# A change to a kernel

A Trainium2 kernel in raw Bass. Each change is traced through the code before it is run; then its result is given, and at the end why.

## The inputs

From the reference program:

~~~python
D_MODEL = 2048
BATCH = 1
SEQ = 256
DEPTH = 2
DEC_BATCH = 8
DEC_SEQ = 4
PAST_LEN = 1024
PAGE_SIZE = 128
N_A_LAYERS = (DEPTH + 1) // 2
N_C_LAYERS = DEPTH // 2
CONV_W = 4
GDN_HEADS = 8
GDN_DK = 128
GDN_DV = 128
GDN_QK = GDN_HEADS * GDN_DK
GDN_WIDTH = GDN_HEADS * GDN_DV
GDN_QKV = 2 * GDN_QK + GDN_WIDTH
GDN_CHUNK = 64
LRU_WIDTH = D_MODEL // 2
LRU_BLOCKS = 8
LRU_BW = LRU_WIDTH // LRU_BLOCKS
LRU_C = 8.0
IN_A = GDN_QKV + GDN_WIDTH + 2 * GDN_HEADS + 2 * LRU_WIDTH
MIX_A = GDN_WIDTH + LRU_WIDTH
MLA_HEADS = 16
Q_LORA = 512
KV_LORA = 512
QK_NOPE = 128
QK_ROPE = 64
V_HEAD = 128
IN_C = Q_LORA + KV_LORA + QK_ROPE
MLA_SCALE = (QK_NOPE + QK_ROPE) ** -0.5
ROPE_BASE = 10000.0
Q_BLOCK = 128
D_FF = 4 * D_MODEL
PLE_DIM = 256
EPS = 1e-6
kernel_name = 'hybrid_gdn_rglru_mla_decoder_step'
~~~

## The kernel

This version passes the check below. Parts that the changes do not touch are left out, as marked.

~~~python
import numpy as np
from contextlib import ExitStack
import concourse.bass as bass
from concourse import mybir
F32 = mybir.dt.float32
F32R = mybir.dt.float32r
I32 = mybir.dt.int32
ALU = mybir.AluOpType
ACT = mybir.ActivationFunctionType
AX = mybir.AxisListType
ds = bass.ds
D_MODEL, SEQ, BS, TS = 2048, 256, 8, 4
NS = BS * TS
NT = SEQ + NS
DEPTH, PLE = 2, 256
HG, DK = 8, 128
QKV, LRU = 3 * HG * DK, 1024
KT = D_MODEL // 128
HM, NOPE, ROPE, VH = 16, 128, 64, 128
QLORA, KVLORA = 512, 512
DFF = 8192
NPG, PAGE = 8, 128
PAST = NPG * PAGE
EPS = 1e-6
MLA_SCALE = (NOPE + ROPE) ** -0.5
CHUNK = 128
LEVELS = 7
PRE = 3 + SEQ + BS * (3 + TS)
PADS = PRE - BS * 7
C_MIX, C_FFN, C_FIN, C_CONV = 0, 32, 64, 80
C_LCONV = C_CONV + 96
C_LB, C_BA, C_BI, C_LAM = C_LCONV + 32, C_LCONV + 40, C_LCONV + 48, C_LCONV + 56
C_GN, C_QN, C_H0 = C_LCONV + 64, C_LCONV + 65, C_LCONV + 73
NPAR = C_H0 + 64
S_QKV = 0
S_Z = S_QKV + 24
S_BA = S_Z + 8
S_LX = S_BA + 2
S_LY = S_LX + 8
S_OUT = S_LY + 8
# ... lines 41 to 43 left out
S_INC = S_GATE0 + 16
S_KPE = S_INC + 8
S_UQ = S_KPE + 2
S_UKV = S_UQ + 8
S_OV = S_UKV + 8
S_WO = S_OV + 4
# ... lines 50 to 52 left out
S_END = S_GATE1 + 16
def constants():
# ... lines 55 to 66 left out
    own = np.zeros((128, BS), f)
# ... lines 68 to 81 left out
    pos = np.concatenate([np.arange(SEQ), np.tile(PAST + np.arange(TS), BS)]).astype(f)
# ... lines 83 to 93 left out
STEPS = {
# ... lines 95 to 101 left out
def bases():
    base = {}
    for steps in STEPS.values():
        total = 0
        for step in steps.split():
            name, _, count = step.partition(":")
            base[name] = total
            total += int(count or 1)
    return base
BASE = bases()
class Own:
    def __init__(self, eng, sem):
        self.eng, self.sem, self.n, self.turns = eng, sem, 0, []
    def after(self, ins):
        ins.then_inc(self.sem, 1)
        self.n += 1
        value = self.n
        for t, per in self.turns:
            value = value + t * per
        self.eng.wait_ge(self.sem, value)
    def loop(self, count, per, body, first=0):
        n0 = self.n
        with self.eng.Fori(first, count) as t:
            if per:
                self.turns.append((t, per))
                self.n = n0 - first * per
            body(t)
            if per:
                self.turns.pop()
                assert self.n - (n0 - first * per) == per, (self.n - n0 + first * per, per)
        self.n = n0 + (count - first) * per
class Row:
    def __init__(self, nc, start):
        self.nc, self.at = nc, start
    def next(self, name, shape):
        t = self.nc.alloc_sbuf_tensor_at(name, [128] + shape, F32, offset=self.at)
        self.at += 4 * int(np.prod(shape))
        return t
class Memory:
    pass
def semaphores(nc, ctx, m):
    def sem(name):
        return ctx.enter_context(nc.semaphore(name))
    def sems(names):
        return [sem(name) for name in names.split()]
# ... lines 147 to 156 left out
    m.r_inv, m.r_ready, m.pre_ready, m.pre_saved, m.hist_in, m.conv_done = sems(
        "r_inv r_ready pre_ready pre_saved hist_in conv_done")
    m.conv_act, m.z_raw, m.z_act, m.ly_raw, m.ly_act, m.gate_mm = sems(
        "conv_act z_raw z_act ly_raw ly_act gate_mm")
# ... lines 161 to 190 left out
    m.identr_set = m.lam_ln = m.lat_done = m.lroot_done = m.l2_sq = m.l2_rt = m.beta_e = m.a_ln = \
        m.eg_done = m.kde_done = m.on_sq = m.on_rt = m.c_sq = m.c_rt = m.cqh_done = m.ckh_done = m.ckn_done = m.ach_done \
        = m.atth_done = sem("act_steps")
# ... lines 194 to 205 left out
def memory(nc, ctx):
# ... lines 207 to 209 left out
    def at(name, offset, shape, dt=F32):
        return nc.alloc_sbuf_tensor_at(name, [128] + shape, dt, offset=offset)
    K = 1024
# ... lines 213 to 219 left out
    R = KT * T1
# ... lines 221 to 229 left out
    m.par = at("par", o + 1536, [320])
# ... lines 231 to 242 left out
    m.conv = at("conv", o, [3 * HG, NT])
# ... lines 244 to 250 left out
    m.xb = at("xb", o, [8, NT])
# ... lines 252 to 255 left out
    m.pre = at("pre", oB + 8 * T1, [2, 2, PRE])
    m.acc = at("acc", oBl, [2, 2, PRE])
# ... lines 258 to 349 left out
    m.ps = ctx.enter_context(nc.psum_tensor("ps", [128, 8, 512], F32))
# ... lines 351 to 364 left out
def ring(S, i):
    return (S + i) % 4
def sync_program(sp, m, a):
    def load(S, i, it, src, view=None):
        j = ring(S, i)
        if not (isinstance(it, int) and S + i + 4 * it < 4):
            sp.wait_ge(m.split_done, it * 4 + (S + i - 3))
        dst = m.W[:, j, :].rearrange("p (k n) -> p k n", k=8) if view is None else view(m.W[:, j, :])
        sp.dma_start(dst, src).then_inc(m.w_full[j], 16)
    def k16(S, w, col0, count, it0=0, rows=None, first=0):
        wv = w.rearrange("(k p) n -> p k n", p=128)
        def turn(t):
            for i in range(4):
                r = slice(8 * (i % 2), 8 * (i % 2) + 8) if rows is None else ds(rows + 8 * (i % 2), 8)
                load(S, i, it0 + t, wv[:, r, ds(t * 512 + (col0 + 256 * (i // 2)), 256)])
        for t in range(first):
            turn(t)
        with sp.Fori(first, count) as t:
            turn(t)
    def small(dst, src, s):
        sp.dma_start(dst, src).then_inc(s, 16)
    small(m.ident[:], a["ident"], m.l_id)
    small(m.prow[0:32, 0, :], a["norm_mix_g"].rearrange("l (k p) -> (l k) p", p=128), m.l_par)
# ... lines 388 to 407 left out
    k16(S_QKV, w, 0, 6, first=1)
# ... lines 409 to 425 left out
    def gates(t):
        for u in range(2):
            if not isinstance(t, int):
                sp.wait_ge(m.gate_mm, 2 * t + (u - 1))
            sp.dma_start(m.gw[:, u, 0, :], a["lru_wa"][0, ds(2 * t + u, 1), :, :].rearrange("k p n -> (k p) n")
                         ).then_inc(m.gw_full[u], 16)
            sp.dma_start(m.gw[:, u, 1, :], a["lru_wi"][0, ds(2 * t + u, 1), :, :].rearrange("k p n -> (k p) n")
                         ).then_inc(m.gw_full[u], 16)
    sp.wait_ge(m.conv_act, 16)
    gates(0)
    small(m.cst0[:], a["cst0"], m.l_c0)
# ... lines 437 to 544 left out
def tensor_program(pe, m):
# ... lines 546 to 548 left out
    TOK = ((0, 128, 0), (128, 128, 1), (256, NS, 2))
    def products(out, wh, wl, xh, xl, start, stop):
        mm(out, wh, xh, start, False)
        mm(out, wh, xl, False, False)
        return mm(out, wl, xh, False, stop)
    def slot_parts(S, i, k):
        j = ring(S, i) % 2
        n = 2048 // k
        return m.Wh[:, j, :].rearrange("p (k n) -> p k n", n=n), m.Wl[:, j, :].rearrange("p (k n) -> p k n", n=n)
    def k16(S, it, Xh, Xl, x_ready, X0, norm=None):
        for u in range(2):
            b = 2 * ((S // 2 + u) % 2)
            for half in range(2):
                i = 2 * u + half
                wh, wl = slot_parts(S, i, 8)
                pe.wait_ge(m.split_done, it * 4 + (S + i + 1))
                for k in range(8):
                    kt = 8 * half + k
                    if kt % 2 == 0 and x_ready is not None:
                        pe.wait_ge(x_ready, X0 + (kt // 2 + 1))
                    if norm is not None and u == 0 and kt == 5:
                        norm_sum(norm)
                    for n in range(2):
                        last = products(ps[:, b + n, 0:NT], wh[:, k, 128 * n:128 * n + 128],
                                        wl[:, k, 128 * n:128 * n + 128], m_x(Xh, kt), m_x(Xl, kt), kt == 0, kt == 15)
                last.then_inc(m.slot_used, 1)
    def m_x(X, kt):
        return X[:, kt, :]
    def one_tile(S, Xh, Xl, x_ready, X0, width, cols):
        b = 2 * (S // 2 % 2)
        for half in range(2):
# ... lines 580 to 582 left out
            for k in range(8):
                kt = 8 * half + k
                if kt % 2 == 0 and x_ready is not None:
                    pe.wait_ge(x_ready, X0 + (kt // 2 + 1))
                last = products(ps[0:cols, b, 0:NT], wh[:, k, 0:cols], wl[:, k, 0:cols], m_x(Xh, kt), m_x(Xl, kt),
                                kt == 0, kt == 15)
            last.then_inc(m.slot_used, 1)
    def norm_sum(n):
        pe.wait_ge(m.ss_done, 8 * n + 8)
        if n:
            pe.wait_ge(m.r_inv, n)
        mm(ps[:, 7, 0:NT], m.ones[:], m.ssacc[:, 0, :], True, False)
        mm(ps[:, 7, 0:NT], m.ones[:], m.ssacc[:, 1, :], False, True).then_inc(m.ss_mm, 1)
# ... lines 596 to 599 left out
        last = tr(ps[:, 4, at:at + rows], m.prow[0:rows, g, :], rows)
# ... lines 601 to 614 left out
        last = tr(ps[:, 5 + k // 16, 24 * (k % 16):24 * (k % 16) + 24], m.hrow[0:24, 128 * k:128 * k + 128], 24)
# ... lines 616 to 618 left out
    A, B = (m.Ah, m.Al), (m.Bh, m.Bl)
    k16(S_QKV, 0, *A, m.fl_done, 0, norm=0)
    with pe.Fori(1, 6) as t:
        k16(S_QKV, t, *A, None, 0)
    with pe.Fori(0, 2) as t:
        k16(S_Z, t, *A, None, 0)
    one_tile(S_BA, *A, None, 0, 64, 40)
    for S in (S_LX, S_LY):
        with pe.Fori(0, 2) as t:
            k16(S, t, *A, None, 0)
# ... lines 629 to 635 left out
    pe.wait_ge(m.csr_done, BASE["csr_done"] + 2)
    pe.wait_ge(m.conv_act, 16)
    def gates(t):
        for u in range(2):
            pe.wait_ge(m.gw_full[u], 32 * t + 32)
            if not isinstance(t, int):
                pe.wait_ge(m.gate_act, 2 * t + (u - 1))
            for g in range(2):
                last = mm(ps[:, 4 + 2 * u + g, 0:NT], m.gw[:, u, g, :], m.xb[:, ds(2 * t + u, 1), :], True, True)
            last.then_inc(m.gate_mm, 1)
    gates(0)
# ... lines 647 to 651 left out
    sel = m.cst0[:, NC0 - NT - 4 * HG:NC0 - NT]
    def head_sums(count):
        for h in range(count):
            last = mm(ps[0:16, 5, 0:NT], sel[:, 15 - h:31 - h], m.sqg[:, h, :], h == 0, h == count - 1)
        return last
    def to_all(row, h):
        n = row.shape[0]
        return mm(ps[:, h % 8, 0:NT], m.ident[0:n, h:h + 1].to_broadcast([n, 128]), row, True, True)
# ... lines 660 to 762 left out
        last = to_all(m.rs16[0:8, :], h)
# ... lines 764 to 768 left out
    def mlp(layer, S, S_P, S_G, X, Y, X0, U0):
# ... lines 770 to 787 left out
        for i in range(2):
            wh, wl = slot_parts(S_P, i, 2)
            pe.wait_ge(m.split_done, S_P + i + 1)
            for n in range(4):
# ... lines 792 to 795 left out
                for o in range(2):
                    c0 = 256 * n + 128 * o
                    for k in range(2):
                        last = products(ps[:, b + o, 0:NT], wh[:, k, c0:c0 + 128], wl[:, k, c0:c0 + 128],
                                        m.pTh[:, k, :], m.pTl[:, k, :], k == 0, k == 1)
                last.then_inc(m.slot_used if n == 3 else m.ple_mm, 1)
        pe.wait_ge(m.ple_ev, 8 * layer + 8)
        with pe.Fori(0, 4) as t:
# ... lines 804 to 815 left out
    ROT = m.cst1[:, NC1 - 128:NC1]
# ... lines 817 to 824 left out
        last = tr(ps[0:n, 7, 64 * c:64 * c + 64], m.kpe[0:64, c0:c0 + n], 64)
# ... lines 826 to 841 left out
        last = mm(ps[:, k, 0:NT], ROT, m.qp[:, k, :], True, True)
# ... lines 843 to 899 left out
        last = tr(ps[0:NS, 3, 128 * k:128 * k + 128], m.c[:, 4 + k, SEQ:NT], 128)
# ... lines 901 to 974 left out
def pe_matmul(m):
    def mm(out, w, x, start, stop):
        if len(x.shape) == 3 and x.shape[1] == 1:
            x = x.rearrange("p a n -> p (a n)")
        return m.nc.tensor.matmul(out, w, x, start=start, stop=stop)
    return mm
def pe_transpose(m):
    def tr(out, x, rows):
        return m.nc.tensor.transpose(out, x, m.ident[0:x.shape[0], 0:x.shape[0]])
    return tr
def split_value(S, i, it):
    return 16 * ((S + i) // 4 + 1) + it * 16
def scalar_program(act, m):
    ps = m.ps
    A = m.nc.scalar.activation
    own = Own(act, m.act_own)
    def split(S, i, it):
        s = S + i
        j = ring(S, i)
        act.wait_ge(m.w_full[j], split_value(S, i, it))
        if not (isinstance(it, int) and s + 4 * it < 2):
            act.wait_ge(m.slot_used, it * 4 + (s - 1))
        for w, x in pieces(s + 4 * it if isinstance(it, int) else -1, m.W[:, j, :], m.Wh[:, j % 2, :]):
            last = A(x, w, ACT.Copy)
        last.then_inc(m.wh_done, 1)
    def k16(S, it, evac, more=True):
        for u in range(2):
            if more or u == 0:
                split(S, 2 * u + 2, it)
                split(S, 2 * u + 3, it)
            if evac:
                evac(u)
    def f_round(n, F, gcol, Xh):
        act.wait_ge(m.h_ready, n + (8 * F + 1))
        for i in range(2):
            g = 1.0 if gcol is None else m.par[:, ds(n * 2 + (gcol + i), 1)]
            last = A(Xh[:, ds(n * 2 + i, 1), :], m.hT[:, ds(n * 2 + i, 1), :], ACT.Copy, scale=g)
        last.then_inc(m.fh_done, 1)
    def root(n):
        act.wait_ge(m.r_inv, n + 1)
        A(m.rB[:], m.rB[:], ACT.Sqrt).then_inc(m.r_ready, 1)
    act.wait_ge(m.l_id, 16)
    A(m.identr[:], m.ident[:], ACT.Copy).then_inc(m.identr_set, 1)
    split(0, 0, 0)
    split(0, 1, 0)
    act.wait_ge(m.lam_abs, BASE["lam_abs"] + 1)
    own.after(A(m.lsp[:, 1, 0:8], m.lsp[:, 0, 8:16], ACT.Exp, scale=-1.0))
    A(m.lsp[:, 1, 8:16], m.lsp[:, 1, 0:8], ACT.Ln, bias=1.0).then_inc(m.lam_ln, 1)
    act.wait_ge(m.par_done, BASE["par_done"] + 1)
    with act.Fori(0, 8) as n:
        f_round(n, 0, C_MIX, m.Ah)
    root(0)
    def conv(n, k, dst):
        u = 0 if k is None else k[1]
        act.wait_ge(m.conv_done, n + 1)
        tail = m.acc[:, u, :, PADS:PRE].rearrange("p i (b s) -> p i b s", s=7)[:, :, :, 0:TS]
        if dst is m.conv:
            A(dst[:, ds(k[0] * 2, 2), 0:SEQ], m.acc[:, u, :, 0:SEQ], ACT.Silu)
            A(dst[:, ds(k[0] * 2, 2), SEQ:NT].rearrange("p i (b t) -> p i b t", t=TS), tail, ACT.Silu
              ).then_inc(m.conv_act, 1)
        else:
            for i in range(2):
                b = m.par[:, ds(k[0] * 2 + (C_LB + i), 1)]
                A(dst[:, ds(k[0] * 2 + i, 1), 0:SEQ].rearrange("p i n -> p (i n)"), m.acc[:, u, i, 0:SEQ],
                  ACT.Identity, bias=b)
                last = A(dst[:, ds(k[0] * 2 + i, 1), SEQ:NT].rearrange("p i (b t) -> p (i b) t", t=TS), tail[:, i],
                         ACT.Identity, bias=b)
            last.then_inc(m.conv_act, 1)
    with act.Fori(0, 6) as t:
        k16(S_QKV, t, lambda u: conv(t * 2 + u, (t * 2 + u, u), m.conv))
    def gated(x, func, raw, done):
        def turn(t):
            def evac(u):
                act.wait_ge(raw, t * 2 + (u + 1))
                A(x[:, ds(t * 4 + 2 * u, 2), :], x[:, ds(t * 4 + 2 * u, 2), :], func).then_inc(done, 1)
            return evac
        return turn
    zt, lyt = gated(m.z, ACT.Silu, m.z_raw, m.z_act), gated(m.ly, ACT.Gelu_apprx_tanh, m.ly_raw, m.ly_act)
    for t in range(2):
        k16(S_Z, t, zt(t))
    split(S_BA, 2, 0)
    split(S_BA, 3, 0)
    with act.Fori(0, 2) as t:
        k16(S_LX, t, lambda u: conv(t * 2 + (12 + u), (t * 2 + u, u), m.xb))
    with act.Fori(0, 2) as t:
        k16(S_LY, t, lyt(t))
    def gates(t):
        for u in range(2):
            act.wait_ge(m.gate_mm, 2 * t + (u + 1))
            for g in range(2):
                last = A(m.lm[:, g, ds(2 * t + u, 1), :].rearrange("p k n -> p (k n)"), ps[:, 4 + 2 * u + g, 0:NT],
                         ACT.Sigmoid, bias=m.par[:, ds(2 * t + (u + 8 * g + C_BA), 1)])
            last.then_inc(m.gate_act, 1)
    with act.Fori(0, 4) as t:
        gates(t)
    act.wait_ge(m.o_cs, 64)
    act.wait_ge(m.lm_done, BASE["lm_done"] + 1)
    A(m.la[:], m.lm[:, 0], ACT.Exp, scale=-1.0)
    A(m.lt[:], m.lm[:, 0], ACT.Tanh).then_inc(m.lat_done, 1)
    act.wait_ge(m.lt_done, BASE["lt_done"] + 1)
    A(m.lt[:], m.lt[:], ACT.Sqrt).then_inc(m.lroot_done, 1)
    act.wait_ge(m.ob_done, BASE["ob_done"] + 1)
    A(m.Bh[:, 8:16, :], m.la[:], ACT.Copy).then_inc(m.mixh_done, 1)
    act.wait_ge(m.conv_act, 12)
    for g in range(2):
        A(m.sqg[:, 8 * g:8 * g + 8, :], m.conv[:, 8 * g:8 * g + 8, :], ACT.Square).then_inc(m.l2_sq, 1)
    act.wait_ge(m.l2_inv, BASE["l2_inv"] + 1)
    A(m.rs16[0:16, :], m.rs16[0:16, :], ACT.Sqrt).then_inc(m.l2_rt, 1)
    act.wait_ge(m.ba_done, BASE["ba_done"] + 1)
    A(m.betaR[0:8, :], m.betaR[0:8, :], ACT.Exp, scale=-1.0).then_inc(m.beta_e, 1)
    act.wait_ge(m.l_ab, 32)
    A(m.alog[0:8, 2:3], m.alog[0:8, 0:1], ACT.Exp)
    act.wait_ge(m.a_abs, BASE["a_abs"] + 1)
    own.after(A(m.eR[0:8, :], m.eR[0:8, :], ACT.Exp, scale=-1.0))
    A(m.eR[0:8, :], m.eR[0:8, :], ACT.Ln, bias=1.0).then_inc(m.a_ln, 1)
    act.wait_ge(m.gc_done, BASE["gc_done"] + 1)
    A(m.gR[0:8, :], m.gcR[0:8, :], ACT.Exp).then_inc(m.eg_done, 1)
    act.wait_ge(m.dl_done, BASE["dl_done"] + 1)
    A(m.eR[0:8, :], m.eR[0:8, :], ACT.Exp).then_inc(m.kde_done, 1)
    conv3 = m.conv[:].rearrange("p (a h) n -> p a h n", a=3)
    def heads(t):
        both = [(x, 4 * x, g) for x, g in enumerate(m.g)]
        for x, b, g in both:
            act.wait_ge(m.head_end, 2 * t + (x + 1))
            A(g.qkv[:], conv3[:, :, ds(2 * t + x, 1), :].rearrange("p a h n -> p a (h n)"), ACT.Copy
              ).then_inc(m.g_stage, 1)
        for x, b, g in both:
            act.wait_ge(m.g_row, 2 * t + (x + 1))
            act.wait_ge(m.g_tr, 2 * t + (x + 1))
# ... lines 1104 to 1130 left out
    act.wait_ge(m.head_end, HG + 2)
    A(m.sqg[:, 0:8, :], m.conv[:, 0:8, :], ACT.Square).then_inc(m.on_sq, 1)
    act.wait_ge(m.on_inv, BASE["on_inv"] + 1)
    A(m.rs16[0:8, :], m.rs16[0:8, :], ACT.Sqrt).then_inc(m.on_rt, 1)
    act.wait_ge(m.og_done, BASE["og_done"] + 1)
    act.wait_ge(m.o_lru, 32)
    A(m.Bh[:, 0:8, :], m.conv[:, 0:8, :], ACT.Copy).then_inc(m.mixh_done, 1)
    for x in range(2):
        act.wait_ge(m.o_s2[x], 16 * HG // 2)
        act.wait_ge(m.o_s8[x], 16 * HG // 2)
    with act.Fori(0, 4) as t:
        k16(S_OUT, t, lambda u: f_round(t * 2 + u, 1, C_FFN, m.Ah))
    root(1)
    def mlp(layer, S, S_P, S_G, Xh, Yh, F):
        def up(c, t):
            def evac(u):
                act.wait_ge(m.u_done, c * 8 + t * 2 + (32 * layer + u + 1))
                own.after(A(m.usq[:], m.u[:], ACT.Square))
                A(Yh[:, ds(t * 4 + 2 * u, 2), :], m.usq[:], ACT.Copy).then_inc(m.fuh_done, 1)
            return evac
        def chunk(c):
            own.loop(4, 2, lambda t: k16(S, c * 8 + t, up(c, t)))
            with act.Fori(0, 4) as t:
                k16(S, c * 8 + t + 4, None)
        own.loop(3, 8, chunk)
        own.loop(4, 2, lambda t: k16(S, t + 24, up(3, t)))
        with act.Fori(0, 4) as t:
            k16(S, t + 28, lambda u: f_round(t * 2 + u, F, None, Xh))
        act.wait_ge(m.pt_done, layer + 1)
        A(m.pTh[:], m.usq[:], ACT.Copy).then_inc(m.ph_done, 1)
        split(S_P, 2, 0)
        split(S_P, 3, 0)
        def gate(t, last):
            def evac(u):
                n = t * 2 + u
                act.wait_ge(m.gt_raw, n + (8 * layer + 1))
                A(m.gt[:], m.gt[:], ACT.Sigmoid).then_inc(m.gt_act, 1)
                if layer == 0:
                    f_round(n, F + 1, C_MIX + 16, Yh)
            k16(S_G, t, evac, more=not last)
        with act.Fori(0, 3 + (layer == 0)) as t:
            gate(t, False)
# ... lines 1173 to 1216 left out
    def probs_t(t, i):
        act.wait_ge(m.sa_pt, 4 * t + (i + 1))
        A(m.PT[:].rearrange("p n r -> p (n r)"), ps[:, 3, :], ACT.Copy).then_inc(m.sa_ptc, 1)
    def values(t, i):
        act.wait_ge(m.spv_mm, 4 * t + (i + 1))
        act.wait_ge(m.sa_r, 4 * t + (i + 1))
        A(m.acc64[0:64, :], ps[0:64, 7, :], ACT.Copy, scale=m.mx8[0:64, i % 2, 6:7]).then_inc(m.sa_av, 1)
# ... lines 1224 to 1229 left out
            if i:
                probs_t(t, i - 1)
            act.wait_ge(m.sa_m, 4 * t + (i + 1))
            w = m.mx8[0:64, i % 2, :]
            A(m.sc8[0:64, 0:PAST], ps[0:64, 0:2, :].rearrange("p b n -> p (b n)"), ACT.Exp, bias=w[:, 2:3],
              scale=MLA_SCALE, accum_out=w[:, 3:4])
            A(m.sc8[0:64, PAST:], m.nsc[0:64, :], ACT.Exp, bias=w[:, 2:3], scale=MLA_SCALE, accum_out=w[:, 4:5]
              ).then_inc(m.sa_e, 1)
            if i:
                values(t, i - 1)
        probs_t(t, 3)
        values(t, 3)
    act.wait_ge(m.sa_acc, 9)
    A(m.ach[:], m.accT[:], ACT.Copy).then_inc(m.ach_done, 1)
    for i in range(6):
        split(S_OV, i, 0)
    act.wait_ge(m.slot_used, S_OV + 4)
    A(m.Ah[:, :, SEQ:NT], ps[:, 0, :].rearrange("p (h t) -> p h t", h=HM), ACT.Copy).then_inc(m.atth_done, 1)
    with act.Fori(0, 4) as t:
        k16(S_WO, t, lambda u: f_round(t * 2 + u, 4, C_FFN + 16, m.Bh))
    root(3)
    mlp(1, S_FFN1, S_PLE1, S_GATE1, m.Bh, m.Ah, 5)
    root(4)
    for g in range(4):
        for c, n in ((0, 128), (1, 128), (2, NS)):
            act.wait_ge(m.y_tr, 3 * g + c + 1)
            A(m.ytok[0:n, c, 512 * g:512 * g + 512], ps[0:n, 3 * (g % 2) + c, :], ACT.Copy).then_inc(m.y_done, 1)
def vector_program(dve, m):
    ps = m.ps
    V = m.nc.vector
    own = Own(dve, m.dve_own)
    TT, TS2, STT = V.tensor_tensor, V.tensor_scalar, V.scalar_tensor_tensor
    MUL, ADD, SUB, MAX = ALU.mult, ALU.add, ALU.subtract, ALU.max
    def f(x):
        return x.bitcast(F32)
    def over(ap, n):
        return ap.unsqueeze(1).to_broadcast([ap.shape[0], n, ap.shape[1]])
    def split(S, i, it):
        j = ring(S, i)
        dve.wait_ge(m.wh_done, it * 4 + (S + i + 1))
        parts = [pieces(S + i + 4 * it if isinstance(it, int) else -1, m.W[:, j, :], x[:, j % 2, :])
                 for x in (m.Wl, m.Wh)]
        for (w, low), (_, high) in zip(*parts):
            last = TT(low, w, f(high), SUB)
        last.then_inc(m.split_done, 1)
    def k16(S, it, evac, more=True):
        for u in range(2):
            if more or u == 0:
                split(S, 2 * u + 2, it)
                split(S, 2 * u + 3, it)
            dve.wait_ge(m.slot_used, it * 4 + (S + 2 * u + 2))
            b = 2 * ((S // 2 + u) % 2)
            evac(u, ps[:, b:b + 2, 0:NT])
    def f_low(n, F, gcol, Xh, Xl):
        dve.wait_ge(m.fh_done, n + (8 * F + 1))
        if gcol is None:
            last = TT(Xl[:, ds(n * 2, 2), :], m.hT[:, ds(n * 2, 2), :], f(Xh[:, ds(n * 2, 2), :]), SUB)
        else:
            for i in range(2):
                t = ds(n * 2 + i, 1)
                last = STT(Xl[:, t, :], m.hT[:, t, :], m.par[:, ds(n * 2 + (gcol + i), 1)], f(Xh[:, t, :]), MUL, SUB)
        last.then_inc(m.fl_done, 1)
    def add_to_h(n, x):
        TT(m.hT[:, ds(n * 2, 2), :], m.hT[:, ds(n * 2, 2), :], x, ADD).then_inc(m.h_ready, 1)
    def norm(n):
        dve.wait_ge(m.ss_mm, n + 1)
        ms = m.ssacc[:, 0, :]
        own.after(TS2(ms, ps[:, 7, 0:NT], 1.0 / D_MODEL, EPS, MUL, ADD))
        V.reciprocal(m.rB[:], ms).then_inc(m.r_inv, 1)
        dve.wait_ge(m.r_ready, n + 1)
        newton(m.rB[:], ms, m.ssacc[:, 1, :])
        TT(m.rB[:], m.rB[:], m.ssacc[:, 1, :], MUL).then_inc(m.r_done, 1)
        dve.wait_ge(m.r_done, n + 1)
    def newton(r, x, factor):
        own.after(TT(factor, r, r, MUL))
        own.after(TT(factor, factor, x, MUL))
        own.after(TS2(factor, factor, -0.5, 1.5, MUL, ADD))
    dve.sem_inc(m.head_end, 2)
    dve.sem_inc(m.kv_ev, 1)
    dve.wait_ge(m.par_tr, BASE["par_tr"] + 1)
    V.tensor_copy(m.par[:, 0:NPAR], ps[:, 4, 0:NPAR]).then_inc(m.par_done, 1)
    dve.wait_ge(m.par_done, BASE["par_done"] + 1)
    lam, nl = m.par[:, C_LAM:C_LAM + 8], m.lsp[:, 0, 0:8]
    own.after(TS2(nl, lam, -1.0, None, MUL))
    TT(m.lsp[:, 0, 8:16], nl, lam, MAX).then_inc(m.lam_abs, 1)
    dve.wait_ge(m.lam_ln, BASE["lam_ln"] + 1)
    own.after(STT(m.lsp[:, 2, 0:8], nl, 0.0, m.lsp[:, 1, 8:16], MAX, ADD))
    own.after(TS2(m.lsp[:, 2, 8:16], m.lsp[:, 2, 0:8], 8.0, None, MUL))
    for n in range(8):
        dve.wait_ge(m.x_tr, n + 1)
        b = 2 * (n % 2)
        V.tensor_copy(m.hT[:, 2 * n:2 * n + 2, :], ps[:, b:b + 2, 0:NT]).then_inc(m.h_ready, 1)
        f_low(n, 0, C_MIX, m.Ah, m.Al)
    split(0, 0, 0)
    split(0, 1, 0)
    dve.wait_ge(m.hist_tr, BASE["hist_tr"] + 1)
    V.tensor_copy(m.hist[:, 0:16, :].rearrange("p k n -> p (k n)"), ps[:, 5, 0:384])
    V.tensor_copy(m.hist[:, 16:32, :].rearrange("p k n -> p (k n)"), ps[:, 6, 0:384]).then_inc(m.hist_done, 1)
    norm(0)
    r_p, r_s = m.rB[:, 0:SEQ], m.rB[:, SEQ:NT]
    def conv(n, tile, col, taps):
        def evac(u, x):
            if not isinstance(n, int):
                dve.wait_ge(m.pre_saved, n + (u - 1))
            TT(m.pre[:, u, :, 3:3 + SEQ], x[:, :, 0:SEQ], over(r_p, 2), MUL)
            rows = m.pre[:, u, :, PADS:PRE].rearrange("p i (b s) -> p i b s", s=7)
            for i in range(2):
                last = TT(rows[:, i, :, 3:7], x[:, i, SEQ:NT].rearrange("p (b t) -> p b t", t=TS),
                          r_s.rearrange("p (b t) -> p b t", t=TS), MUL)
            last.then_inc(m.pre_ready, 1)
            dve.wait_ge(m.pre_ready, n + (u + 1))
            dve.wait_ge(m.hist_in, n + (u + 1))
            if not isinstance(n, int):
                dve.wait_ge(m.conv_act, n + (u - 1))
            for w in range(4):
                for i in range(2):
                    g = m.par[:, ds(tile + (2 * u + i + col + taps * w), 1)]
                    x_w, o = m.pre[:, u, i, w:w + PRE - 3], m.acc[:, u, i, 0:PRE - 3]
                    last = STT(o, x_w, g, o, MUL, ADD) if w else TS2(o, x_w, g, None, MUL)
                if w < 3:
                    own.after(last)
            last.then_inc(m.conv_done, 1)
        return evac
    k16(S_QKV, 0, conv(0, 0, C_CONV, 24))
    own.loop(6, 6, lambda t: k16(S_QKV, t, conv(t * 2, t * 4, C_CONV, 24)), first=1)
    def scaled(dst, sem):
        def turn(t):
            def evac(u, x):
                TT(dst[:, ds(t * 4 + 2 * u, 2), :], x, over(m.rB[:], 2), MUL).then_inc(sem, 1)
            return evac
        return turn
    zt, lyt, ct = scaled(m.z, m.z_raw), scaled(m.ly, m.ly_raw), scaled(m.c, m.c_raw)
    for t in range(2):
        k16(S_Z, t, zt(t))
    split(S_BA, 2, 0)
    split(S_BA, 3, 0)
    dve.wait_ge(m.slot_used, S_BA + 2)
    b = 2 * (S_BA // 2 % 2)
    TT(m.betaR[0:8, :], ps[0:8, b, 0:NT], m.rB[0:8, :], MUL)
    TT(m.gR[0:8, :], ps[32:40, b, 0:NT], m.rB[32:40, :], MUL).then_inc(m.ba_done, 1)
    own.loop(2, 6, lambda t: k16(S_LX, t, conv(t * 2 + 12, t * 4, C_LCONV, 8)))
    with dve.Fori(0, 2) as t:
        k16(S_LY, t, lyt(t))
    for g in range(2):
        dve.wait_ge(m.cs_tr, BASE["cs_tr"] + g + 1)
        V.tensor_copy(m.csrow[0:27, 2048 * g:2048 * g + 2048], ps[0:27, 4:8, :].rearrange("p b n -> p (b n)")
                      ).then_inc(m.csr_done, 1)
    dve.wait_ge(m.gate_act, 8)
    dve.wait_ge(m.conv_act, 16)
    sp8 = m.lsp[:, 2, 8:16].unsqueeze(2).to_broadcast([128, 8, NT])
    TT(m.lm[:, 0], m.lm[:, 0], sp8, MUL).then_inc(m.lm_done, 1)
    own.after(TT(m.lm[:, 1], m.lm[:, 1], m.xb[:], MUL))
    dve.wait_ge(m.lat_done, BASE["lat_done"] + 1)
    own.after(TT(m.lm[:, 0], m.la[:], m.la[:], MUL))
    STT(m.lt[:], m.lm[:, 0], 1.0, m.lt[:], ADD, MUL).then_inc(m.lt_done, 1)
    dve.wait_ge(m.lroot_done, BASE["lroot_done"] + 1)
    own.after(TT(m.lt[:], m.lt[:], m.lm[:, 1], MUL))
    hs = m.lm[:, 0]
    for k in range(8):
        V.tensor_tensor_scan(hs[:, k, 0:SEQ], m.la[:, k, 0:SEQ], m.lt[:, k, 0:SEQ], 0.0, MUL, ADD)
    row = lambda x, t: x[:, :, SEQ:NT].rearrange("p k (b t) -> p k b t", t=TS)[:, :, :, t]
    before = m.par[:, C_H0:C_H0 + 64].rearrange("p (b k) -> p k b", k=8)
    for t in range(TS):
        own.after(TT(row(hs, t), row(m.la, t), before, MUL))
        own.after(TT(row(hs, t), row(hs, t), row(m.lt, t), ADD))
        before = row(hs, t)
    V.tensor_copy(m.lo[:, 0:8], hs[:, :, SEQ - 1]).then_inc(m.lo_done, 1)
    V.tensor_copy(m.lo[:, 8:72].rearrange("p (b k) -> p k b", k=8), row(hs, TS - 1)).then_inc(m.lo_done, 1)
    dve.wait_ge(m.ly_act, 4)
    TT(m.la[:], hs, m.ly[:], MUL).then_inc(m.ob_done, 1)
    dve.wait_ge(m.lo_tr, BASE["lo_tr"] + 1)
    V.tensor_copy(m.lrow[0:72, :], ps[0:72, 4, 0:128]).then_inc(m.lrow_done, 1)
    dve.wait_ge(m.mixh_done, 1)
    TT(m.Bl[:, 8:16, :], m.la[:], f(m.Bh[:, 8:16, :]), SUB).then_inc(m.mixl_done, 1)
    dve.wait_ge(m.l2_sum, BASE["l2_sum"] + 1)
    own.after(TS2(m.ms16[0:16, :], ps[0:16, 5, 0:NT], EPS, None, ADD))
    V.reciprocal(m.rs16[0:16, :], m.ms16[0:16, :]).then_inc(m.l2_inv, 1)
    dve.wait_ge(m.l2_rt, BASE["l2_rt"] + 1)
    newton(m.rs16[0:16, :], m.ms16[0:16, :], m.nf16[0:16, :])
    qsc = m.cst0[0:16, NC0 - NT - 1:NC0 - NT]
    STT(m.rs16[0:16, :], m.rs16[0:16, :], qsc, m.nf16[0:16, :], MUL, MUL).then_inc(m.l2_ref, 1)
    for g in range(2):
        dve.wait_ge(m.l2_mm, BASE["l2_mm"] + g + 1)
        x = m.conv[:, 8 * g:8 * g + 8, :]
        TT(x, x, ps[:, :, 0:NT], MUL).then_inc(m.l2_done, 1)
    be, g_, gc, e = m.betaR[0:8, :], m.gR[0:8, :], m.gcR[0:8, :], m.eR[0:8, :]
    dve.wait_ge(m.beta_e, BASE["beta_e"] + 1)
    own.after(TS2(be, be, 1.0, None, ADD))
    V.reciprocal(be, be).then_inc(m.beta_done, 1)
    dve.wait_ge(m.l_ab, 32)
    dve.wait_ge(m.ba_done, BASE["ba_done"] + 1)
    own.after(TS2(g_, g_, m.alog[0:8, 1:2], None, ADD))
    STT(e, g_, -1.0, g_, MUL, MAX).then_inc(m.a_abs, 1)
    dve.wait_ge(m.a_ln, BASE["a_ln"] + 1)
    own.after(STT(g_, g_, 0.0, e, MAX, ADD))
    own.after(TS2(g_, g_, m.alog[0:8, 2:3], -1.0, MUL, MUL))
    dve.wait_ge(m.l_c0, 16)
    V.tensor_tensor_scan(gc, m.cst0[0:8, NC0 - NT:NC0], g_, 0.0, MUL, ADD).then_inc(m.gc_done, 1)
    dve.wait_ge(m.gc_done, BASE["gc_done"] + 1)
    for c0, c1, n in ((0, SEQ, CHUNK), (SEQ, NT, TS)):
        x = gc[:, c0:c1].rearrange("p (c n) -> p c n", n=n)
        end = x[:, :, n - 1:n].to_broadcast([8, (c1 - c0) // n, n])
        last = TT(e[:, c0:c1].rearrange("p (c n) -> p c n", n=n), end, x, SUB)
    last.then_inc(m.dl_done, 1)
    dve.wait_ge(m.eg_done, BASE["eg_done"] + 1)
    dve.wait_ge(m.beta_done, BASE["beta_done"] + 1)
    STT(g_, g_, -1.0, be, MUL, MUL).then_inc(m.nbg_done, 1)
    own.after(V.memset(m.scal[:], 0.0))
    dve.wait_ge(m.scal_tr, BASE["scal_tr"] + 1)
# ... lines 1439 to 1441 left out
        last = V.tensor_copy(sc[0:n, :, c, :], pv[0:n, :, c, :])
# ... lines 1443 to 1448 left out
    def heads(t):
        def each():
            return [(x, 4 * x, g, [[g.sc1[:, 3 * q + c:3 * q + c + 1] for c in range(3)] for q in range(4)])
                    for x, g in enumerate(m.g)]
        CH = ((0, 128), (1, 128), (2, NS))
        for x, b, g, _ in each():
            dve.wait_ge(m.head_end, 2 * t + (x + 1))
            V.tensor_copy(g.sc1[:], m.scal[:, ds(2 * t + x, 1), :].rearrange("p h q -> p (h q)"))
            TS2(g.rows[0:8, :, :], m.bg[0:8, :, :], m.ident[0:8, ds(2 * t + x, 1)], None, MUL).then_inc(m.g_row, 1)
        for x, b, g, (beta, nbg, kde, gcs) in each():
            dve.wait_ge(m.g_bb, 2 * t + (x + 1))
            for c in range(2):
                STT(g.dec[:, 128 * c:128 * c + 128], ps[:, b + 2, 128 * c:128 * c + 128], gcs[c], up, SUB, ALU.min)
            STT(g.dec[0:NS, SEQ:NT], ps[0:NS, b + 2, SEQ:NT], gcs[2][0:NS], up_s, SUB, ALU.min)
            V.tensor_copy(g.BB[:], ps[:, b + 3, 0:NT]).then_inc(m.g_diff, 1)
            for c, n in CH:
                TS2(g.vb[0:n, c, :], ps[0:n, b + 1, 128 * c:128 * c + 128], beta[c][0:n], None, MUL)
        for x, b, g, _ in each():
            dve.wait_ge(m.g_eb, 2 * t + (x + 1))
# ... lines 1468 to 1490 left out
        for n in range(1, LEVELS):
# ... lines 1492 to 1497 left out
            for x, b, g, _ in each():
# ... lines 1499 to 1502 left out
                flat = g.TT[:].rearrange("p a c n -> p (a c n)")
                TT(flat, flat, ps[:, b + 2, :], SUB).then_inc(m.g_lt if n < LEVELS - 1 else m.g_inv, 1)
        for x, b, g, _ in each():
            dve.wait_ge(m.g_xs, 2 * t + (x + 1))
            ends = g.Eb[:, SEQ:NT].rearrange("p (b t) -> p b t", t=TS)[:, :, TS - 1:TS].to_broadcast([128, BS, 128])
            TT(g.S8[:], g.S8[:], ends, MUL)
        for x, b, g, (beta, nbg, kde, gcs) in each():
            dve.wait_ge(m.g_xtr, 2 * t + (x + 1))
            STT(g.Rs[0:NS, :], ps[0:NS, b + 1, 384:512], nbg[2][0:NS], g.vb[0:NS, 2, :], MUL, ADD)
            dve.wait_ge(m.g_x1, 2 * t + (x + 1))
            STT(g.R1[:], ps[:, b + 2, 0:128], nbg[1], g.vb[:, 1, :], MUL, ADD).then_inc(m.g_rs, 1)
        for x, b, g, _ in each():
            dve.wait_ge(m.g_s2, 2 * t + (x + 1))
            STT(g.S2[:], g.S1[:], g.Eb[:, SEQ - 1:SEQ], ps[:, b, 256:384], MUL, ADD).then_inc(m.s2_done, 1)
            dve.wait_ge(m.g_vns, 2 * t + (x + 1))
            TT(g.Vm[0:NS], over(g.vn[0:NS, 2, :], BS), belongs.unsqueeze(2).to_broadcast([NS, BS, 128]), MUL
               ).then_inc(m.g_vm, 1)
        for x, b, g, _ in each():
            dve.wait_ge(m.g_o, 2 * t + (x + 1))
            o = m.conv[:, ds(2 * t + x, 1), :].rearrange("p h n -> p (h n)")
            V.tensor_copy(o[:, 0:SEQ], ps[:, b + 1, 0:SEQ])
            TT(o[:, SEQ:NT], ps[:, b + 1, SEQ:NT], g.oS[:], ADD)
            dve.wait_ge(m.g_ds, 2 * t + (x + 1))
            s8 = g.S8[:].rearrange("p b v -> p (b v)")
            TT(s8, s8, ps[:, b + 2:b + 4, :].rearrange("p b n -> p (b n)"), ADD).then_inc(m.s8_done, 1)
            dve.wait_ge(m.s8_done, 2 * t + (x + 1))
            V.tensor_copy(g.sc1[:, 0:1], m.scal[:, 0, 0:1]).then_inc(m.head_end, 1)
    own.loop(HG // 2, 6, heads)
    dve.wait_ge(m.on_sum, BASE["on_sum"] + 1)
    own.after(TS2(m.ms16[0:8, :], ps[0:8, 5, 0:NT], 1.0 / DK, EPS, MUL, ADD))
    V.reciprocal(m.rs16[0:8, :], m.ms16[0:8, :]).then_inc(m.on_inv, 1)
    dve.wait_ge(m.on_rt, BASE["on_rt"] + 1)
# ... lines 1535 to 1537 left out
    dve.wait_ge(m.z_act, 4)
    o = m.conv[:, 0:8, :]
    own.after(TT(o, o, ps[:, :, 0:NT], MUL))
    STT(o, o, m.par[:, C_GN:C_GN + 1], m.z[:], MUL, MUL).then_inc(m.og_done, 1)
    dve.wait_ge(m.mixh_done, 2)
    TT(m.Bl[:, 0:8, :], o, f(m.Bh[:, 0:8, :]), SUB).then_inc(m.mixl_done, 1)
    def residual(F, gcol, Xh, Xl):
        def turn(t):
            def evac(u, x):
                add_to_h(t * 2 + u, x)
                f_low(t * 2 + u, F, gcol, Xh, Xl)
            return evac
        return turn
    res = residual(1, C_FFN, m.Ah, m.Al)
    with dve.Fori(0, 4) as t:
        k16(S_OUT, t, res(t))
    norm(1)
    def mlp(layer, S, S_P, S_G, X, Y, F):
        def up(c, t):
            def evac(u, x):
                n = t * 2 + u
                STT(m.u[:], x, 0.0, over(m.rB[:], 2), MAX, MUL).then_inc(m.u_done, 1)
                dve.wait_ge(m.fuh_done, c * 8 + n + (32 * layer + 1))
                TT(Y[1][:, ds(n * 2, 2), :], m.usq[:], f(Y[0][:, ds(n * 2, 2), :]), SUB).then_inc(m.fu_done, 1)
            return evac
        def down(t):
            def evac(u, x):
                hh = m.hT[:, ds(t * 4 + 2 * u, 2), :]
                TT(hh, hh, x, ADD)
            return evac
        with dve.Fori(0, 3) as c:
            with dve.Fori(0, 4) as t:
# ... lines 1570 to 1581 left out
        for i in range(2):
            for n in range(4):
                if n < 3:
                    dve.wait_ge(m.ple_mm, 6 * layer + 3 * i + n + 1)
                else:
                    dve.wait_ge(m.slot_used, S_P + i + 1)
                b, q = 2 * ((S_P // 2 + n) % 2), 4 * i + n
# ... lines 1589 to 1591 left out
        def gate(t):
            def evac(u, x):
                n = t * 2 + u
                dve.wait_ge(m.h_ready, n + 8 * (F + 1))
                V.tensor_copy(m.gt[:], x).then_inc(m.gt_raw, 1)
                dve.wait_ge(m.gt_act, n + (8 * layer + 1))
                own.after(TT(m.gt[:], m.gt[:], m.ple[:, ds(n * 2, 2), :], MUL))
                add_to_h(n, m.gt[:])
                if layer == 0:
                    f_low(n, F + 1, C_MIX + 16, *Y)
            return evac
        if layer:
            own.loop(3, 2, lambda t: k16(S_G, t, gate(t)))
            k16(S_G, 3, gate(3), more=False)
        else:
            own.loop(4, 2, lambda t: k16(S_G, t, gate(t)))
    mlp(0, S_FFN0, S_PLE0, S_GATE0, (m.Ah, m.Al), (m.Bh, m.Bl), 2)
    norm(2)
# ... lines 1610 to 1615 left out
    for g in range(2):
        dve.wait_ge(m.c_mm, BASE["c_mm"] + g + 1)
        last = TS2(m.msc[:, g, :], ps[:, 4 + g, 0:NT], 1.0 / QLORA, EPS, MUL, ADD)
    own.after(last)
    V.reciprocal(m.rc[:], m.msc[:]).then_inc(m.c_inv, 1)
# ... lines 1621 to 1625 left out
        last = TT(x, x, over(m.rc[:, g, :], 4), MUL)
    own.after(last)
    TT(m.c[:], m.c[:], m.par[:, C_QN:C_QN + 8].unsqueeze(2).to_broadcast([128, 8, NT]), MUL).then_inc(m.cn_done, 1)
    cm3, new = m.cst1[:, 0:384], m.cst1[:, 384:384 + 2 * NS - TS]
    cos, sin = m.cst1[:, NC1 - 128 - 2 * NT:NC1 - 128 - NT], m.cst1[:, NC1 - 128 - NT:NC1 - 128]
# ... lines 1631 to 1636 left out
    own.after(TT(m.rtmp[:, 0, :], ps[:, 6, 0:NT], sin, MUL))
    TT(m.kpe[:], m.kpe[:], m.rtmp[:, 0, :], ADD).then_inc(m.kpe_done, 1)
    dve.wait_ge(m.ckh_done, BASE["ckh_done"] + 1)
    TT(m.ckl[:], m.c[:, 4:8, :], f(m.ckh[:]), SUB).then_inc(m.ckl_done, 1)
# ... lines 1641 to 1654 left out
    own.after(TT(m.qp[:], m.qp[:], over(cos, 8), MUL))
    TT(m.qp[:], m.qp[:], m.rtmp[:], ADD).then_inc(m.qp_done, 1)
    for i in range(8):
        dve.wait_ge(m.kv_k, i + 1)
# ... lines 1659 to 1666 left out
    def heads(t):
        for u in range(2):
            dve.wait_ge(m.pa_s, 2 * t + (u + 1))
            own.after(TT(m.sc2[:, u, :], ps[:, u, 0:384], cm3, ADD))
            V.reduce_max(m.mx2[:, 2 * u, 0:1], m.sc2[:, u, 0:128], AX.X)
            own.after(V.reduce_max(m.mx2[:, 2 * u + 1, 0:1], m.sc2[:, u, 128:384], AX.X))
            TS2(m.mx2[:, 2 * u:2 * u + 2, 1:2], m.mx2[:, 2 * u:2 * u + 2, 0:1], -MLA_SCALE, None, MUL
                ).then_inc(m.pa_m, 1)
        for u in range(2):
            dve.wait_ge(m.pa_e, 2 * t + (u + 1))
            own.after(V.reciprocal(m.mx2[:, 2 * u:2 * u + 2, 3:4], m.mx2[:, 2 * u:2 * u + 2, 2:3]))
            TS2(m.sc2[:, u, 0:128], m.sc2[:, u, 0:128], m.mx2[:, 2 * u, 3:4], None, MUL)
            TS2(m.sc2[:, u, 128:384], m.sc2[:, u, 128:384], m.mx2[:, 2 * u + 1, 3:4], None, MUL).then_inc(m.pa_p, 1)
        dve.wait_ge(m.pa_ah, t + 1)
        TT(m.Al[:, ds(t * 2, 2), 0:SEQ], ps[:, 4:6, 0:SEQ], f(m.Ah[:, ds(t * 2, 2), 0:SEQ]), SUB
           ).then_inc(m.patt_out, 1)
    own.loop(8, 6, heads)
    for g in range(2):
        x = m.qp[64 * g:64 * g + 64, :, SEQ:NT].rearrange("p k (b t) -> p b k t", t=TS)
        out = m.qrs[0:64].rearrange("p b (k g) t -> p b k g t", g=2)[:, :, :, g, :]
        last = V.tensor_copy(out, x)
    own.after(last)
    dve.sem_inc(m.sa_acc, 1)
    def probs_n(t, i):
        dve.wait_ge(m.sa_pt, 4 * t + (i + 1))
        V.tensor_copy(m.PTn[0:NS, :], ps[0:NS, 6, 0:64]).then_inc(m.sa_nt, 1)
    def values(t, i):
        dve.wait_ge(m.sa_at, 4 * t + (i + 1))
        V.tensor_copy(m.accT[:, :, :, ds(t * 16 + 4 * i, 4)],
                      ps[:, 6, 128:384].rearrange("p (k h t) -> p k h t", k=4, h=HM)).then_inc(m.sa_acc, 1)
    def samples(t):
        for i in range(4):
# ... lines 1699 to 1708 left out
            V.reduce_max(w[:, 0:1], ps[0:64, 0:2, :].rearrange("p b n -> p (b n)"), AX.X)
            own.after(TT(m.nsc[0:64, :], ps[0:64, 2, 0:NS], new[0:64, ds(t * -16 + (NS - TS - 4 * i), NS)], ADD))
            own.after(V.reduce_max(w[:, 1:2], m.nsc[0:64, :], AX.X))
            own.after(TT(w[:, 0:1], w[:, 0:1], w[:, 1:2], MAX))
            TS2(w[:, 2:3], w[:, 0:1], -MLA_SCALE, None, MUL).then_inc(m.sa_m, 1)
            dve.wait_ge(m.sa_e, 4 * t + (i + 1))
            own.after(TT(w[:, 5:6], w[:, 3:4], w[:, 4:5], ADD))
            V.reciprocal(w[:, 6:7], w[:, 5:6]).then_inc(m.sa_r, 1)
            if i:
                values(t, i - 1)
        probs_n(t, 3)
        values(t, 3)
    own.loop(2, 16, samples)
    dve.wait_ge(m.ach_done, BASE["ach_done"] + 1)
    TT(m.acl[:], m.accT[:], f(m.ach[:]), SUB).then_inc(m.acl_done, 1)
# ... lines 1724 to 1734 left out
    for k in range(KT):
        STT(m.hT[:, k, :], m.hT[:, k, :], m.par[:, C_FIN + k:C_FIN + k + 1], m.rB[:], MUL, MUL
            ).then_inc(m.yn_done, 1)
def gpsimd_program(g, m):
    G = m.nc.gpsimd
    own = Own(g, m.pool_own)
    MUL, ADD = ALU.mult, ALU.add
    def squares(n, F):
        if n:
            g.wait_ge(m.r_done, n)
        own.after(G.memset(m.ssacc[:], 0.0))
        def tiles(t):
            g.wait_ge(m.h_ready, t + (8 * F + 1))
            x = m.hT[:, ds(t * 2, 2), :]
            own.after(G.tensor_tensor(m.sqt[:], x, x, MUL))
            G.tensor_tensor(m.ssacc[:], m.ssacc[:], m.sqt[:], ADD).then_inc(m.ss_done, 1)
            g.wait_ge(m.ss_done, t + (8 * n + 1))
        own.loop(8, 1, tiles)
    G.memset(m.ones[:], 1.0).then_inc(m.ones_set, 1)
    G.memset(m.pre[:, :, :, 0:3], 0.0)
    squares(0, 0)
    g.wait_ge(m.hist_done, BASE["hist_done"] + 1)
    def conv(n, tile):
        for u in range(2):
            if not isinstance(n, int):
                g.wait_ge(m.conv_done, n + (u - 1))
            rows = m.pre[:, u, :, PADS:PRE].rearrange("p i (b s) -> p i b s", s=7)
            x = m.hist[:, ds(tile + 2 * u, 2), :].rearrange("p i (b w) -> p i b w", w=3)
            G.tensor_copy(rows[:, :, :, 0:3], x).then_inc(m.hist_in, 1)
            g.wait_ge(m.pre_ready, n + (u + 1))
            out = m.cs[:, ds(tile + 2 * u, 2), :]
            G.tensor_copy(out[:, :, 0:3], m.pre[:, u, :, SEQ:SEQ + 3])
            G.tensor_copy(out[:, :, 3:27].rearrange("p i (b w) -> p i b w", w=3), rows[:, :, :, 4:7]
                          ).then_inc(m.pre_saved, 1)
    conv(0, 0)
    with g.Fori(1, 6) as t:
        conv(t * 2, t * 4)
    with g.Fori(0, 2) as t:
        conv(t * 2 + 12, t * 4 + 24)
    squares(1, 1)
    squares(2, 3)
    g.wait_ge(m.pa_o, 1)
    def stage(t):
        g.wait_ge(m.kv_ev, 9)
        g.wait_ge(m.pa_o, t + 1)
        G.tensor_copy(m.vs2[:], m.vtok[:, :, ds(t * 256, 256)]).then_inc(m.pa_stage, 1)
# ... lines 1781 to 1790 left out
        def _(sp):
            sync_program(sp, m, a)
        @block.scalar
        def _(act):
            scalar_program(act, m)
        @block.vector
        def _(dve):
            vector_program(dve, m)
        @block.tensor
        def _(pe):
            tensor_program(pe, m)
        @block.gpsimd
        def _(g):
            gpsimd_program(g, m)
_OUTS = [("y_prompt", (1, SEQ, D_MODEL)), ("y_sample", (BS, TS, D_MODEL)), ("gdn_p", (1, 1, HG, DK, DK)),
# ... lines 1806 to 1809 left out
def kernel(**inputs):
# ... lines 1811 to 1815 left out
    for name, x in [*inputs.items(), ("ident", ident), ("cst0", c0), ("cst1", c1)]:
        x = np.ascontiguousarray(x)
        arrays[f"in_{name}"] = x
        aps[name] = nc.dram_tensor(f"in_{name}", x.shape, mybir.dt.from_np(x.dtype), kind="ExternalInput").ap()
    for name, shape in _OUTS:
        aps[name] = nc.dram_tensor(f"out_{name}", shape, F32, kind="ExternalOutput").ap()
# ... lines 1822 to 1825 left out
~~~

## The check

Each version is built for the chip and then run in the instruction-level simulator with its race detector on. The run must end, and the outputs must be finite and agree with the reference within bounds. A version can fail by a data race, a semaphore race, a deadlock, NaN or inf, wrong values, a read of memory that it has not written, or a refusal by the build. The simulator fills memory that was never written with NaN and refuses most reads of bytes that still belong to an earlier tile. The race detector takes semaphore waits and drains, with what follows from them, as order. Queue order serves between TensorE's matmuls and transposes, except in the row-tile case below; on another engine it does not order a compute instruction's write after an earlier compute instruction's read, whatever the distance. It also counts as data races, when nothing orders them, two engines on one PSUM bank and 32-partition quadrant, reads included; two matmuls from different row tiles of one tiling mode into one bank and quadrant; and two Pool instructions in which different Q7 cores both read or both write the same 16 partitions, the cores being counted from each operand's start partition. A wait on an engine's compute instruction covers its earlier compute instructions. Most reads of SBUF or PSUM bytes last written under another tensor's name are refused, padding included.

## Change 1, to the kernel above

~~~diff
--- before.py
+++ after.py
@@ -1040,8 +1040,12 @@
                 last = A(dst[:, ds(k[0] * 2 + i, 1), SEQ:NT].rearrange("p i (b t) -> p (i b) t", t=TS), tail[:, i],
                          ACT.Identity, bias=b)
             last.then_inc(m.conv_act, 1)
-    with act.Fori(0, 6) as t:
-        k16(S_QKV, t, lambda u: conv(t * 2 + u, (t * 2 + u, u), m.conv))
+    def conv_after(S, t, n, dst):
+        k16(S, t, lambda u: conv(t * 2 + (n + u - 1), (t * 2 + (u - 1), 1 - u), dst))
+    k16(S_QKV, 0, lambda u: conv(0, (0, 0), m.conv) if u else None)
+    with act.Fori(1, 6) as t:
+        conv_after(S_QKV, t, 0, m.conv)
+    conv(11, (11, 1), m.conv)
     def gated(x, func, raw, done):
         def turn(t):
             def evac(u):
@@ -1054,8 +1058,9 @@
         k16(S_Z, t, zt(t))
     split(S_BA, 2, 0)
     split(S_BA, 3, 0)
-    with act.Fori(0, 2) as t:
-        k16(S_LX, t, lambda u: conv(t * 2 + (12 + u), (t * 2 + u, u), m.xb))
+    k16(S_LX, 0, lambda u: conv(12, (0, 0), m.xb) if u else None)
+    conv_after(S_LX, 1, 12, m.xb)
+    conv(15, (3, 1), m.xb)
     with act.Fori(0, 2) as t:
         k16(S_LY, t, lyt(t))
     def gates(t):
@@ -1272,11 +1277,13 @@
         for (w, low), (_, high) in zip(*parts):
             last = TT(low, w, f(high), SUB)
         last.then_inc(m.split_done, 1)
-    def k16(S, it, evac, more=True):
+    def k16(S, it, evac, more=True, between=None):
         for u in range(2):
             if more or u == 0:
                 split(S, 2 * u + 2, it)
                 split(S, 2 * u + 3, it)
+            if between is not None:
+                between(u)
             dve.wait_ge(m.slot_used, it * 4 + (S + 2 * u + 2))
             b = 2 * ((S // 2 + u) % 2)
             evac(u, ps[:, b:b + 2, 0:NT])
@@ -1327,31 +1334,38 @@
     V.tensor_copy(m.hist[:, 16:32, :].rearrange("p k n -> p (k n)"), ps[:, 6, 0:384]).then_inc(m.hist_done, 1)
     norm(0)
     r_p, r_s = m.rB[:, 0:SEQ], m.rB[:, SEQ:NT]
-    def conv(n, tile, col, taps):
+    def conv(n):
         def evac(u, x):
-            if not isinstance(n, int):
+            if not isinstance(n, int) or n >= 2:
                 dve.wait_ge(m.pre_saved, n + (u - 1))
+                dve.wait_ge(m.conv_done, n + (u - 1))
             TT(m.pre[:, u, :, 3:3 + SEQ], x[:, :, 0:SEQ], over(r_p, 2), MUL)
             rows = m.pre[:, u, :, PADS:PRE].rearrange("p i (b s) -> p i b s", s=7)
             for i in range(2):
                 last = TT(rows[:, i, :, 3:7], x[:, i, SEQ:NT].rearrange("p (b t) -> p b t", t=TS),
                           r_s.rearrange("p (b t) -> p b t", t=TS), MUL)
             last.then_inc(m.pre_ready, 1)
-            dve.wait_ge(m.pre_ready, n + (u + 1))
-            dve.wait_ge(m.hist_in, n + (u + 1))
-            if not isinstance(n, int):
-                dve.wait_ge(m.conv_act, n + (u - 1))
-            for w in range(4):
-                for i in range(2):
-                    g = m.par[:, ds(tile + (2 * u + i + col + taps * w), 1)]
-                    x_w, o = m.pre[:, u, i, w:w + PRE - 3], m.acc[:, u, i, 0:PRE - 3]
-                    last = STT(o, x_w, g, o, MUL, ADD) if w else TS2(o, x_w, g, None, MUL)
-                if w < 3:
-                    own.after(last)
-            last.then_inc(m.conv_done, 1)
         return evac
-    k16(S_QKV, 0, conv(0, 0, C_CONV, 24))
-    own.loop(6, 6, lambda t: k16(S_QKV, t, conv(t * 2, t * 4, C_CONV, 24)), first=1)
+    def taps(n, u, tile, col, count):
+        dve.wait_ge(m.pre_ready, n + 1)
+        dve.wait_ge(m.hist_in, n + 1)
+        if not isinstance(n, int) or n >= 2:
+            dve.wait_ge(m.conv_act, n - 1)
+        for w in range(4):
+            for i in range(2):
+                g = m.par[:, ds(tile + (i + col + count * w), 1)]
+                x_w, o = m.pre[:, u, i, w:w + PRE - 3], m.acc[:, u, i, 0:PRE - 3]
+                last = STT(o, x_w, g, o, MUL, ADD) if w else TS2(o, x_w, g, None, MUL)
+            if w < 3:
+                own.after(last)
+        last.then_inc(m.conv_done, 1)
+    def conv_section(S, first, count, n, col, tap):
+        def turn(t):
+            k16(S, t, conv(t * 2 + n), between=lambda u: taps(t * 2 + (n + u - 1), 1 - u, t * 4 + (2 * u - 2), col, tap))
+        own.loop(count, 6, turn, first=first)
+        taps(2 * count + n - 1, 1, 4 * count - 2, col, tap)
+    k16(S_QKV, 0, conv(0), between=lambda u: taps(0, 0, 0, C_CONV, 24) if u else None)
+    conv_section(S_QKV, 1, 6, 0, C_CONV, 24)
     def scaled(dst, sem):
         def turn(t):
             def evac(u, x):
@@ -1367,7 +1381,9 @@
     b = 2 * (S_BA // 2 % 2)
     TT(m.betaR[0:8, :], ps[0:8, b, 0:NT], m.rB[0:8, :], MUL)
     TT(m.gR[0:8, :], ps[32:40, b, 0:NT], m.rB[32:40, :], MUL).then_inc(m.ba_done, 1)
-    own.loop(2, 6, lambda t: k16(S_LX, t, conv(t * 2 + 12, t * 4, C_LCONV, 8)))
+    k16(S_LX, 0, conv(12), between=lambda u: taps(12, 0, 0, C_LCONV, 8) if u else None)
+    k16(S_LX, 1, conv(14), between=lambda u: taps(13 + u, 1 - u, 2 * u + 2, C_LCONV, 8))
+    taps(15, 1, 6, C_LCONV, 8)
     with dve.Fori(0, 2) as t:
         k16(S_LY, t, lyt(t))
     for g in range(2):
~~~

### Trace

1. Hunks in order.
- Scalar, QKV: the `Fori(0, 6)` becomes a peeled trip 0, a `Fori(1, 6)` using `conv_after`, and a trailing `conv(11, (11, 1), m.conv)`. It touches `acc`, `m.conv`, `conv_done`, `conv_act`.
- Scalar, LX: the loop becomes two Python-integer trips plus `conv(15, (3, 1), m.xb)`.
- Vector `k16`: a `between(u)` hook after the splits, before the `slot_used` wait.
- Vector `conv`: keeps only the `pre` writes, gains a `conv_done` wait and the guard `n >= 2`. The tap chain moves to `taps(n, u, tile, col, count)`, run one pair later.
- Vector LX: integer trips, then `taps(15, 1, 6, C_LCONV, 8)`.

2. Index mapping on Vector. With pair number c, the old code used tile 2c and buffer c mod 2. In `turn(t)`, c = 2t+u-1, the buffer is `1 - u`, and the tile is `t * 4 + (2 * u - 2)` = 2c. Trip t=1: u=0 gives c=1, buffer 1, tile 2; u=1 gives c=2, buffer 0, tile 4. Trip 3: c=5 and 6, tiles 10 and 12. Trip 5: c=9 and 10, tiles 18 and 20. The tail `taps(2*6+0-1, 1, 22, ...)` is c=11, tile 22. In trip 0, `taps(0, 0, 0, ...)` runs only for u=1. Every c from 0 to 11 appears once. LX: 12 (tile 0), 13 (2), 14 (4), 15 (6), with buffers 0, 1, 0, 1. These match.

3. Index mapping on Scalar. `conv(t*2+(n+u-1), (t*2+(u-1), 1-u), dst)` gives c=1,2 at t=1, c=5,6 at t=3, c=9,10 at t=5, then 11. For LX: 12 with k=0, `conv_after(S_LX, 1, 12, ...)` gives 13 with k=1 buffer 1 and 14 with k=2 buffer 0, then 15 with k=3. The bias column `k[0]*2 + (C_LB+i)` follows k. `m.xb` tiles 0 to 7 are all written.

4. The own counter: does the assertion in `Own.loop` hold? One `taps` calls `own.after` three times. A steady trip has two, so 6, equal to `per`. Trip 0 adds 3 before the loop. Inside, `self.n = n0 - 6` plus t*6 yields n0 at t=1, so the first waited value is n0+1. After five trips n is n0+30, and the tail adds 3, total 36 as in the old code. LX adds 3+6+3=12, the old total. Later absolute counts therefore stay right.

5. Can the new `pre` write overrun a tap read? Pair c writes `pre[u]`, last read by `taps(c-2)`. The added `dve.wait_ge(m.conv_done, n + (u - 1))` asks for c-1, and pairs 0..c-2 make exactly c-1 increments. For c=3, the value is 2, so taps(1) is complete. The increment sits on the i=1 instruction, and a wait on it covers the i=0 one. For c=0,1 the guard skips, and nothing has used the buffers earlier in this role. For c=12 the integer guard is true and waits 11; c=13 waits 12. The Pool save read is held by `pre_saved` at the same numbers. Closed in both parts.

6. Pool's side. Pool writes the history columns `rows[..., 0:3]` of pair c after `conv_done` c-1, hence after taps(c-2). Vector writes columns 3:7 of the same rows, and 3:259; the rows start at PADS = 259. These are disjoint. Pool's save waits `pre_ready` c+1, and the next writer waits `pre_saved`. `taps(c)` waits `pre_ready` c+1 and `hist_in` c+1, so all its input is landed, including the memset prefix, an earlier Pool instruction.

7. `acc`. `taps(c)` overwrites `acc[1-u]`, read by Scalar `conv(c-2)`. The wait `conv_act` >= c-1 counts conv(0..c-2). At c=1 in the register loop the wait is for 0, harmless. At c=2 it is 1. For integers c=12 it is 11; c=15 is 14. The tap chain within one buffer is read-after-write on one engine, and `own.after(last)` stands between w levels. Scalar reads only after `conv_done` c+1. No hole.

8. Deadlock, trip 1. Scalar: split slots 6,7, then conv(1) waits conv_done 2. Vector: splits 6,7 need wh_done 7,8, supplied by those splits; then taps(1) waits conv_act 0, pre_ready 2, hist_in 2. Pool's history write for pair 1 follows its save of pair 0, which needs only pre_ready 1. So taps(1) runs, conv(1) follows, and Scalar splits 8,9; Vector splits these, runs taps(2), which needs conv_act 1 from conv(0), issued in Scalar's trip 0 at u=1 after taps(0). Could trip 0 block? Scalar splits 2,3 and 4,5, then conv(0); Vector splits 2,3, evacuates pair 0, splits 4,5, runs taps(0). Scalar's split of slot 5 waits slot_used 4, from PE on slots 0..3, which Vector has split before needing 4,5. It proceeds.

9. Deadlock, middle and last. At t=3 Vector's taps(5) needs conv_act 4, from conv(3), issued at t=2, u=0 in Scalar. At t=5 taps(9), taps(10) need conv(7), conv(8). The tail taps(11) needs conv_act 10: conv(9), issued in Scalar's trip 5 before its last splits. Then Scalar `conv(11)` gets conv_done 12 and goes on to the Z splits, which Vector requests only after taps(11). LX: Scalar's conv(12) follows splits at u=1, and Vector's taps(12) follows its splits there. Conv(13), (14), (15) line up alike. SP's wait for `conv_act` 16 needs no load beyond those the old order consumed before its conv(15). No cycle appears.

10. PSUM reuse by TensorE. Pair p+2 writes the banks of pair p. PE waits `split_done` for its own first slot. Vector performs that split after evacuation of pair p: evac(p), then splits of pair p+2, with taps(p) after these splits. The splits' completion covers the earlier PSUM reads. Delaying the taps moves neither. The taps read only SBUF, so no new bank access arises.

11. Integer trips in LX. `split` now calls `pieces(S+i+4*it, ...)` with 36..43 instead of -1. `pieces` is left out; Z already passes integers 26..33, including S_BA's slots 32 and 33, and `split(S_BA, 2, 0)` passes 34. Slots 36..43 are ordinary LX and LY weights of full width. Both engines pass the same integer, so the pieces agree. Nothing printed shows a narrower cut.

12. Builder forms. `n - 1` subtracts from a register expression; printed code adds negative constants such as `n + (u - 1)` and multiplies by -16. Subtraction of a constant is the same arithmetic, but the printed lines do not prove it is accepted. The offsets are never negative: t starts at 1, so tile is at least 2. The parameter named `count` in `taps` is 24 or 8, and does not clash with the section's count. Lambdas run within their trip, so late binding does no harm. Operands are the old ones, with the old shapes.

13. Weighing. All counts, indices and orders close. The riskiest new access is the write of `m.pre[:, u]` now issued next to a delayed tap reading; it is closed by `dve.wait_ge(m.conv_done, n + (u - 1))`. What remains is the unseen `pieces` and the subtraction form. The forecast is that the version passes.

Verdict before the run: it passes the check (chance of passing: 90 in 100).

### Result

The version passed the check.

## Why change 1 passed

A near version deadlocked:

~~~text
DeadlockException: Deadlock detected!
simulate(): machine quiescent with 44 timeline(s) still parked — deadlock:
  core 0 I-13538: parked on SemWait { wait: SyncWait { sync_type: semaphore, id: 128, ant_name: Some("pre_ready"), wait_mode: sem_ge_imm, wait_value: Some(2), wait_reg: None }, receive_overhead_ns: 35 }
  core 0 I-13825: parked on SemWait { wait: SyncWait { sync_type: semaphore, id: 114, ant_name: Some("split_done"), wait_mode: sem_ge_reg, wait_value: None, wait_reg: Some("SP_tmp_239") }, receive_overhead_ns: 0 }
[cut]
~~~

From that version to this one (the hunks that bear on the fault; one other is left out):

~~~diff
--- before.py
+++ after.py
@@ -1041,6 +1041,10 @@
                          ACT.Identity, bias=b)
             last.then_inc(m.conv_act, 1)
-    with act.Fori(0, 6) as t:
-        k16(S_QKV, t, lambda u: conv(t * 2 + u, (t * 2 + u, u), m.conv))
+    def conv_after(S, t, n, dst):
+        k16(S, t, lambda u: conv(t * 2 + (n + u - 1), (t * 2 + (u - 1), 1 - u), dst))
+    k16(S_QKV, 0, lambda u: conv(0, (0, 0), m.conv) if u else None)
+    with act.Fori(1, 6) as t:
+        conv_after(S_QKV, t, 0, m.conv)
+    conv(11, (11, 1), m.conv)
     def gated(x, func, raw, done):
         def turn(t):
@@ -1055,6 +1059,7 @@
     split(S_BA, 2, 0)
     split(S_BA, 3, 0)
-    with act.Fori(0, 2) as t:
-        k16(S_LX, t, lambda u: conv(t * 2 + (12 + u), (t * 2 + u, u), m.xb))
+    k16(S_LX, 0, lambda u: conv(12, (0, 0), m.xb) if u else None)
+    conv_after(S_LX, 1, 12, m.xb)
+    conv(15, (3, 1), m.xb)
     with act.Fori(0, 2) as t:
         k16(S_LY, t, lyt(t))
~~~

The easiest place to break was the order of Scalar's splits against its `conv`. Vector now issues `taps(0, 0, 0, C_CONV, 24)` only after its own splits of slots 4 and 5, which wait `m.wh_done` at 5 and 6. Scalar must therefore finish those two splits before it waits `m.conv_done` at 1. The line `k16(S_QKV, 0, lambda u: conv(0, (0, 0), m.conv) if u else None)` ensures that.

The near version kept `k16(S_QKV, t, lambda u: conv(t * 2 + u, (t * 2 + u, u), m.conv))`. Scalar then waited for taps(0) before splitting slot 4, while Vector waited for that split before taps(0). The message fits. One instruction is parked on `pre_ready` 2, likely Pool's wait for pair 1. Another is parked on `split_done`, likely SP's next load. The Scalar and Vector waits are not among the printed lines, so that pair rests on the code.

`conv(12, (0, 0), m.xb) if u else None` prevents the same cycle in the LX section. That section was not reached in the near run, so its failure there is not run. The deciding rule comes from the code: each engine's instruction stream stops at its own wait.

On a chip. No chip run of this version is shown, and a pass in the simulator leaves that open.

The trace in hindsight. The forecast was right. Step 8 decided it: Scalar splits slots 4 and 5 before conv(0), and step 9 carries the order through later trips, the tail and LX. Recounting gives 36 and 12 own increments, `conv_done` waits of 11 and 12 for pairs 12 and 13, PADS 259, and integer slots 36 to 43; all agree. Step 11 rested on the left-out `pieces`, and step 12 left the form `n - 1` open; the pass settles both for this build and simulator run. Step 9's remark on SP's loads rested partly on left-out lines. Step 13 ranked the `pre` write as riskiest, while the near run shows the split order was the place that actually broke.

To carry over. When one engine's step is moved behind its later splits, check that the engine feeding those splits does not wait for the moved step before it feeds them, in the peeled first trip and in every section that uses the new order.
